# Layer-0 input loading: eight resident x tiles with one semaphore each, placed in the tap and score buffers

A Trainium2 kernel in raw Bass, reviewed for correctness before it was run.

## The reference

~~~python
import math
import jax, jax.numpy as jnp
from jax import lax
import numpy as np
D_MODEL = 1024
BATCH = 1
SEQ = 1024
DEPTH = 2
D_MIX = D_MODEL
HEAD_DIM = 64
D_M = D_MIX // 4
M_HEADS = D_M // HEAD_DIM
M_CHUNK = 64
D_A = D_MIX // 4
A_HEADS = D_A // HEAD_DIM
IDX_HEADS = 4
IDX_DIM = 64
TOPK_MAX = 256
Q_BLOCK = 128
D_S = D_MIX // 2
S_HEADS = D_S // HEAD_DIM
S_GROUPS = 2
S_STATE = 128
S_CONV = 4
S_CHUNK = 64
CONV_DIM = D_S + 2 * S_GROUPS * S_STATE
ROPE_THETA = 500000.0
ROPE_DIM = HEAD_DIM // 4
D_FF = -(-8 * D_MODEL // (3 * 256)) * 256
EPS = 1e-6
N_IN = (4 * D_M + 2 * M_HEADS) + (3 * D_A + IDX_HEADS * IDX_DIM + IDX_DIM + IDX_HEADS) + (D_S + CONV_DIM + S_HEADS)
kernel_name = "hymba_style_mlstm_dsa_ssd_hybrid"
def _split_points():
    sizes = (D_M, D_M, D_M, D_M, M_HEADS, M_HEADS,
             D_A, D_A, D_A, IDX_HEADS * IDX_DIM, IDX_DIM, IDX_HEADS,
             D_S, CONV_DIM, S_HEADS)
    return [int(v) for v in np.cumsum(sizes)[:-1]]
def rms_norm(x, w):
    xf = x.astype(jnp.float32)
    y = xf * lax.rsqrt(jnp.mean(xf * xf, axis=-1, keepdims=True) + EPS)
    return (y * w.astype(jnp.float32)).astype(x.dtype)
def rope_partial(x, positions):
    half = ROPE_DIM // 2
    inv_freq = jnp.power(jnp.float32(ROPE_THETA), -jnp.arange(half, dtype=jnp.float32) / half)
    ang = positions.astype(jnp.float32)[..., None] * inv_freq
    cos = jnp.cos(ang)[:, :, None, :]
    sin = jnp.sin(ang)[:, :, None, :]
    x1 = x[..., :half].astype(jnp.float32)
    x2 = x[..., half:ROPE_DIM].astype(jnp.float32)
    rot = jnp.concatenate([x1 * cos - x2 * sin, x2 * cos + x1 * sin], axis=-1).astype(x.dtype)
    return jnp.concatenate([rot, x[..., ROPE_DIM:]], axis=-1)
def mlstm_chunkwise(q, k, v, i_pre, f_pre):
    B, S, H, d = q.shape
    L = M_CHUNK
    nc = S // L
    f32 = jnp.float32
    def to_chunks(t):
        t = t.reshape(B, nc, L, H, *t.shape[3:])
        return jnp.moveaxis(t, (1, 3), (0, 2))
    qc = to_chunks(q.astype(f32) * (d ** -0.5))
    kc = to_chunks(k.astype(f32))
    vc = to_chunks(v.astype(f32))
    ic = to_chunks(i_pre.astype(f32))
    lfc = to_chunks(jax.nn.log_sigmoid(f_pre.astype(f32)))
    causal = jnp.tril(jnp.ones((L, L), dtype=bool))
    def step(carry, inp):
        C, n, m = carry
        qb, kb, vb, ib, lfb = inp
        b = jnp.cumsum(lfb, axis=-1)
        log_d = jnp.where(causal, b[..., :, None] - b[..., None, :] + ib[..., None, :], -jnp.inf)
        m_inter = b + m[..., None]
        m_t = jnp.maximum(m_inter, jnp.max(log_d, axis=-1))
        s = jnp.einsum('bhtd,bhsd->bhts', qb, kb) * jnp.exp(log_d - m_t[..., None])
        scale = jnp.exp(m_inter - m_t)
        num = (jnp.einsum('bhts,bhsd->bhtd', s, vb)
               + scale[..., None] * jnp.einsum('bhtd,bhde->bhte', qb, C))
        den = jnp.sum(s, axis=-1) + scale * jnp.einsum('bhtd,bhd->bht', qb, n)
        h = num / jnp.maximum(jnp.abs(den), jnp.exp(-m_t))[..., None]
        b_last = b[..., -1]
        log_w = b_last[..., None] - b + ib
        m_new = jnp.maximum(b_last + m, jnp.max(log_w, axis=-1))
        w = jnp.exp(log_w - m_new[..., None])
        decay = jnp.exp(b_last + m - m_new)
        C_new = decay[..., None, None] * C + jnp.einsum('bhs,bhsd,bhse->bhde', w, kb, vb)
        n_new = decay[..., None] * n + jnp.einsum('bhs,bhsd->bhd', w, kb)
        return (C_new, n_new, m_new), h
    init = (jnp.zeros((B, H, d, d), f32), jnp.zeros((B, H, d), f32), jnp.zeros((B, H), f32))
    _, hc = lax.scan(step, init, (qc, kc, vc, ic, lfc))
    return jnp.moveaxis(hc, (0, 2), (1, 3)).reshape(B, S, H, d)
def dsa_attention(q, k, v, q_idx, k_idx, w_idx):
    B, S, H, d = q.shape
    top_k = min(TOPK_MAX, S // 4)
    nb = S // Q_BLOCK
    f32 = jnp.float32
    key_pos = jnp.arange(S)
    k_idx_f = k_idx.astype(f32)
    def blocks(t):
        return jnp.moveaxis(t.reshape(B, nb, Q_BLOCK, *t.shape[2:]), 1, 0)
    def one_block(inp):
        qb, qib, wb, qpos = inp
        dots = jnp.einsum('bthd,bsd->bths', qib.astype(f32), k_idx_f) * (IDX_DIM ** -0.5)
        score = jnp.einsum('bth,bths->bts', wb.astype(f32), jax.nn.relu(dots))
        causal = key_pos[None, :] <= qpos[:, None]
        score = jnp.where(causal[None], score, -jnp.inf)
        _, sel = lax.top_k(score, top_k)
        valid = sel <= qpos[None, :, None]
        k_sel = jax.vmap(lambda kk, ii: kk[ii])(k, sel)
        v_sel = jax.vmap(lambda vv, ii: vv[ii])(v, sel)
        logits = jnp.einsum('bthd,btkhd->bthk', qb.astype(f32), k_sel.astype(f32)) * (d ** -0.5)
        logits = jnp.where(valid[:, :, None, :], logits, -jnp.inf)
        p = jax.nn.softmax(logits, axis=-1)
        return jnp.einsum('bthk,btkhd->bthd', p, v_sel.astype(f32))
    out = lax.map(one_block, (blocks(q), blocks(q_idx), blocks(w_idx),
                              jnp.arange(S).reshape(nb, Q_BLOCK)))
    return jnp.moveaxis(out, 0, 1).reshape(B, S, H, d)
def ssd_chunked(x, dt, A, Bh, Ch):
    B, S, H, P = x.shape
    N = Bh.shape[-1]
    L = S_CHUNK
    nc = S // L
    def to_chunks(t):
        return jnp.moveaxis(t.reshape(B, nc, L, *t.shape[2:]), 1, 0)
    causal = jnp.tril(jnp.ones((L, L), dtype=bool))
    def step(state, inp):
        xb, dtb, Bb, Cb = inp
        acum = jnp.cumsum(dtb * A, axis=1)
        seg = jnp.where(causal[None, :, :, None], acum[:, :, None, :] - acum[:, None, :, :], -jnp.inf)
        scores = jnp.einsum('bthn,bshn->btsh', Cb, Bb) * jnp.exp(seg)
        y_intra = jnp.einsum('btsh,bshp->bthp', scores, xb * dtb[..., None])
        y_inter = jnp.einsum('bthn,bhpn->bthp', Cb, state) * jnp.exp(acum)[..., None]
        a_last = acum[:, -1]
        w = jnp.exp(a_last[:, None, :] - acum) * dtb
        state_new = (state * jnp.exp(a_last)[..., None, None]
                     + jnp.einsum('bshn,bsh,bshp->bhpn', Bb, w, xb))
        return state_new, y_intra + y_inter
    init = jnp.zeros((B, H, P, N), jnp.float32)
    _, yc = lax.scan(step, init, (to_chunks(x), to_chunks(dt), to_chunks(Bh), to_chunks(Ch)))
    return jnp.moveaxis(yc, 0, 1).reshape(B, S, H, P)
def ssd_mixer(xbc_raw, z, dt_raw, conv_w, conv_b, dt_bias, a_log, d_skip, norm_w):
    B, S, _ = xbc_raw.shape
    f32 = jnp.float32
    xbc = lax.conv_general_dilated(
        xbc_raw, conv_w[:, None, :], window_strides=(1,), padding=[(S_CONV - 1, 0)],
        dimension_numbers=('NWC', 'WIO', 'NWC'), feature_group_count=CONV_DIM) + conv_b
    xbc = jax.nn.silu(xbc.astype(f32))
    xs, Bm, Cm = jnp.split(xbc, [D_S, D_S + S_GROUPS * S_STATE], axis=-1)
    xs = xs.reshape(B, S, S_HEADS, HEAD_DIM)
    rep = S_HEADS // S_GROUPS
    Bh = jnp.repeat(Bm.reshape(B, S, S_GROUPS, S_STATE), rep, axis=2)
    Ch = jnp.repeat(Cm.reshape(B, S, S_GROUPS, S_STATE), rep, axis=2)
    dt = jax.nn.softplus(dt_raw.astype(f32) + dt_bias.astype(f32))
    A = -jnp.exp(a_log.astype(f32))
    y = ssd_chunked(xs, dt, A, Bh, Ch) + d_skip.astype(f32)[:, None] * xs
    gated = y.reshape(B, S, D_S) * jax.nn.silu(z.astype(f32))
    out = rms_norm(gated.reshape(B, S, S_GROUPS, D_S // S_GROUPS), norm_w.reshape(S_GROUPS, -1))
    return out.reshape(B, S, D_S)
def hybrid_layer(x, positions, norm_w, w_in, gate_b, m_norm_w, conv_w, conv_b,
                 dt_bias, a_log, d_skip, s_norm_w, w_out, w_gate, w_up, w_down):
    B, S, _ = x.shape
    h = rms_norm(x, norm_w[0])
    proj = h @ w_in
    (mq, mk, mv, mo, mi, mf, aq, ak, av, iq, ik, iw, sz, sxbc, sdt) = jnp.split(proj, _split_points(), axis=-1)
    def heads(t, n):
        return t.reshape(B, S, n, -1)
    hm = mlstm_chunkwise(heads(mq, M_HEADS), heads(mk, M_HEADS), heads(mv, M_HEADS),
                         mi + gate_b[:M_HEADS], mf + gate_b[M_HEADS:])
    hm = rms_norm(hm, m_norm_w.reshape(M_HEADS, HEAD_DIM)).reshape(B, S, D_M)
    hm = (jax.nn.sigmoid(mo.astype(jnp.float32)) * hm).astype(x.dtype)
    aq_r = rope_partial(heads(aq, A_HEADS), positions)
    ak_r = rope_partial(heads(ak, A_HEADS), positions)
    iq_r = rope_partial(heads(iq, IDX_HEADS), positions)
    ik_r = rope_partial(ik[:, :, None, :], positions)[:, :, 0, :]
    ha = dsa_attention(aq_r, ak_r, heads(av, A_HEADS), iq_r, ik_r, iw * (IDX_HEADS ** -0.5))
    ha = ha.reshape(B, S, D_A).astype(x.dtype)
    hs = ssd_mixer(sxbc, sz, sdt, conv_w, conv_b, dt_bias, a_log, d_skip, s_norm_w).astype(x.dtype)
    mix = jnp.concatenate([hm, ha, hs], axis=-1) @ w_out
    x = x + rms_norm(mix, norm_w[1])
    h = rms_norm(x, norm_w[2])
    ff = (jax.nn.silu(h @ w_gate) * (h @ w_up)) @ w_down
    return x + rms_norm(ff, norm_w[3])
def setup_inputs(seed: int = 0) -> dict:
    key = jax.random.key(seed)
    ks = jax.random.split(key, 18)
    f32 = jnp.float32
    nrm = lambda k, shape, s: jax.random.normal(k, shape, f32) * s
    x = jax.random.normal(ks[0], (BATCH, SEQ, D_MODEL), f32)
    positions = jnp.broadcast_to(jnp.arange(SEQ, dtype=jnp.int32), (BATCH, SEQ))
    norm_w = 1.0 + nrm(ks[1], (DEPTH, 4, D_MODEL), 0.02)
    w_in = nrm(ks[2], (DEPTH, D_MODEL, N_IN), D_MODEL ** -0.5)
    i_bias = nrm(ks[3], (DEPTH, M_HEADS), 0.1)
    f_bias = jax.random.uniform(ks[4], (DEPTH, M_HEADS), f32, 3.0, 6.0)
    mlstm_gate_bias = jnp.concatenate([i_bias, f_bias], axis=-1)
    mlstm_norm_w = 1.0 + nrm(ks[5], (DEPTH, D_M), 0.02)
    conv_w = nrm(ks[6], (DEPTH, S_CONV, CONV_DIM), S_CONV ** -0.5)
    conv_b = nrm(ks[7], (DEPTH, CONV_DIM), 0.02)
    dt0 = jnp.exp(jax.random.uniform(ks[8], (DEPTH, S_HEADS), f32, math.log(1e-3), math.log(1e-1)))
    dt_bias = dt0 + jnp.log(-jnp.expm1(-dt0))
    a_log = jnp.log(jax.random.uniform(ks[9], (DEPTH, S_HEADS), f32, 1.0, 16.0))
    d_skip = 1.0 + nrm(ks[10], (DEPTH, S_HEADS), 0.1)
    ssd_norm_w = 1.0 + nrm(ks[11], (DEPTH, D_S), 0.02)
    w_out = nrm(ks[12], (DEPTH, D_MIX, D_MODEL), D_MIX ** -0.5)
    w_gate = nrm(ks[13], (DEPTH, D_MODEL, D_FF), D_MODEL ** -0.5)
    w_up = nrm(ks[14], (DEPTH, D_MODEL, D_FF), D_MODEL ** -0.5)
    w_down = nrm(ks[15], (DEPTH, D_FF, D_MODEL), D_FF ** -0.5)
    return {"x": x, "positions": positions, "norm_w": norm_w, "w_in": w_in,
            "mlstm_gate_bias": mlstm_gate_bias, "mlstm_norm_w": mlstm_norm_w,
            "conv_w": conv_w, "conv_b": conv_b, "dt_bias": dt_bias, "a_log": a_log,
            "d_skip": d_skip, "ssd_norm_w": ssd_norm_w, "w_out": w_out,
            "w_gate": w_gate, "w_up": w_up, "w_down": w_down}
def reference(x, positions, norm_w, w_in, mlstm_gate_bias, mlstm_norm_w, conv_w, conv_b,
              dt_bias, a_log, d_skip, ssd_norm_w, w_out, w_gate, w_up, w_down):
    for l in range(DEPTH):
        x = hybrid_layer(x, positions, norm_w[l], w_in[l], mlstm_gate_bias[l], mlstm_norm_w[l],
                         conv_w[l], conv_b[l], dt_bias[l], a_log[l], d_skip[l], ssd_norm_w[l],
                         w_out[l], w_gate[l], w_up[l], w_down[l])
    return x
_drawn_inputs = setup_inputs
def setup_inputs(seed=0):
    import zlib
    import numpy as np
    out = dict(_drawn_inputs(seed))
    spreads = {}
    factors = {}
    for name, (base, spread) in spreads.items():
        noise = np.random.default_rng([zlib.crc32(name.encode()), seed]).standard_normal(out[name].shape)
        drawn = base * np.exp(spread * noise) if base else spread * noise
        out[name] = __import__('jax').numpy.asarray(drawn.astype(out[name].dtype))
    for name, factor in factors.items():
        out[name] = (out[name] * factor).astype(out[name].dtype)
    return out
~~~

## The kernel before

This version passed the check below.

Parts that the change does not touch are left out, as marked.

~~~python
from contextlib import ExitStack
import numpy as np
import concourse.bass as bass
from concourse import mybir
F32 = mybir.dt.float32
F32R = mybir.dt.float32r
F16 = mybir.dt.float16
BF16 = mybir.dt.bfloat16
U8 = mybir.dt.uint8
I32 = mybir.dt.int32
ACT = mybir.ActivationFunctionType
ALU = mybir.AluOpType
AX = mybir.AxisListType
P = 128
D = 1024
S = 1024
DEPTH = 2
KT = D // P
NT = S // P
PLACES = 4
ROWS = 2
HALF = 512
HD = 64
MH = 4
AH = 4
SH = 8
SG = 2
DFF = 2816
FB = DFF // 256
TOPK = 256
EPS = 1e-6
NEG = -1e30
KEPT = 6
EARLY = 8
U_EARLY = 22
U_LATE = 27
TWO_PI_PARTS = (6.28125, 0.0019350051879882812, 3.0198e-07)
C_MQ, C_MK, C_MV, C_MO = 0, 256, 512, 768
C_MI, C_MF = 1024, 1028
C_AQ, C_AK, C_AV = 1032, 1288, 1544
C_IQ, C_IK, C_IW = 1800, 2056, 2120
C_SZ, C_XBC, C_DT = 2124, 2636, 3660
N_IN = 3668
U_SM, U_IK, U_IQ, U_AK, U_AV, U_AQ = 0, 1, 2, 4, 6, 8
U_XBC, U_SZ, U_MO, U_MQ, U_MK, U_MV = 10, 18, 22, 24, 26, 28
N_PROJ = 30
UNIT_COL = {}
# ... lines 48 to 51 left out
R_I, R_F, R_DT, R_IW = 0, 32, 64, 96
W_X, W_B, W_C, W_Z, W_MO, W_MQ, W_MK, W_MV = 0, 4, 6, 8, 12, 14, 16, 18
NW = 20
N_FORMS = 14 + 18 * (FB - 1) + 4
WO_ORDER = (2, 3, 0, 1, 4, 5, 6, 7)
WO_POOL = 5
K_ID, K_TRI, K_NEG, K_ROT, K_SEL, K_PAIR, K_RST, K_FRQ = 0, 128, 256, 384, 512, 1536, 1792, 2816
N_CONST = 2817
# ... lines 60 to 87 left out
def build(nc, x, positions, norm_w, w_in, gate_b, m_norm_w, conv_w, conv_b, dt_bias, a_log, d_skip, s_norm_w,
          w_out, w_gate, w_up, w_down, table, out):
    rot = nc.dram_tensor("rot_scratch", [2, P, S], F32).ap()
    spill = nc.dram_tensor("proj_scratch", [NW, P, S], F32).ap()
    xmid = nc.dram_tensor("xmid_scratch", [S, D], F32).ap()
    ctx = ExitStack()
    with ctx:
        def sb(name, shape, dt=F32, stack=ctx):
            return stack.enter_context(nc.sbuf_tensor(name, shape, dt))
        signals = {}
        def sig(name, per_layer):
            if name not in signals:
                signals[name] = Signal(ctx.enter_context(nc.semaphore(name)), per_layer)
            return signals[name]
        ps = ctx.enter_context(nc.psum_tensor("ps", [P, 8, HALF], F32))
# ... lines 103 to 117 left out
        KB = 1024
        act_hi = [at(32 * KB * h, f"act_hi{h}", [P, KT, HALF], F32R) for h in range(2)]
        act_lo = [at(32 * KB * h + 16 * KB, f"act_lo{h}", [P, KT, HALF], F32R) for h in range(2)]
        RAW, SPLIT, CONST = 64 * KB, 72 * KB, 88 * KB
# ... lines 122 to 128 left out
        NROW = CONST + 10784
        nrow = [at(NROW + 4 * KB * s, f"nrow{s}", [P, D]) for s in range(2)]
        MIX = NROW + 8 * KB
        CHUNKS = MIX + 8 * KB + 2496
# ... lines 133 to 135 left out
        def after(name, shape, dt=F32):
            t = at(top[0], name, shape, dt)
            n = (4 if dt != U8 else 1) * int(np.prod(shape[1:]))
            top[0] += -(-n // 32) * 32
            return t
        mrow = after("mrow", [P, S])
        arow = after("arow", [P, S])
# ... lines 143 to 149 left out
        assert top[0] == CHUNKS
        tap = [after(f"tap{k}", [P, S]) for k in range(4)]
        score = after("score", [P, sum(width)])
        avr = after("avr", [P, NT, AH * HD])
        aq = after("aq", [P, 2, S])
        ak = after("ak", [P, 2, S])
        iq = after("iq", [P, 2, S])
        stage = [after(f"stage{s}", [P, 3 + S]) for s in range(2)]
        ik = after("ik", [P, S])
        smr = after("smr", [P, S])
        ties = after("ties", [P, sum(width[2:])], U8)
        kth = after("kth", [P, NT - 2])
        held = after("held", [P, NT - 2])
        TAIL = CHUNKS + 101536
# ... lines 164 to 185 left out
        KEEP = top[0]
# ... lines 187 to 190 left out
        ROOM = [CHUNKS + 10 * KB * i for i in range(4)]
        PADS = [r + 8 * KB for r in ROOM]
        BEHIND = CHUNKS + 40 * KB
# ... lines 194 to 196 left out
        QUADS = BEHIND + 16 * KB
        normed_q = [[at(QUADS, "normed00", [P, 4, HALF]), at(QUADS + 8 * KB, "normed01", [P, 4, HALF])],
                    [at(MIX, "normed10", [P, 4, HALF]), at(CONST, "normed11", [P, 4, HALF])]]
        RINGS = QUADS + 16 * KB
# ... lines 201 to 214 left out
        hlo = at(BEHIND + 8 * KB, "hlo", [P, 2, S], F32R)
        yacc = [at(p, f"yacc{t}", [P, D]) for t, p in enumerate(
            (CONST, CONST + 4 * KB, QUADS + 12 * KB, QUADS + 8 * KB, QUADS + 4 * KB, QUADS, MIX, MIX + 4 * KB))]
        resid = [at(ROOM[t // 2] + 4 * KB * (t % 2), f"resid{t}", [P, D])[:, :] for t in range(NT)]
        square = at(KEEP, "square", [P, D])
        nrow_e = [at(KEEP + 8 * KB + 4 * KB * s, f"nrow_e{s}", [P, D]) for s in range(2)]
        def hi_tile(t, k0, k1):
            return act_hi[t // 4][:, k0:k1, (t % 4) * P:(t % 4 + 1) * P]
        def lo_tile(t, k0, k1):
            return act_lo[t // 4][:, k0:k1, (t % 4) * P:(t % 4 + 1) * P]
        def const(k, n):
            return cst[:, k - P:k - P + n]
        const_in = sig("const_in", 0)
        rot_step = sig("rot_step", 0)
        rot_act = sig("rot_act", 0)
        ident_in = sig("ident_in", 0)
        cs_in = sig("cs_in", 32)
        cleared = sig("cleared", 4)
        n1_in = sig("n1_in", 16)
        bcol_in = sig("bcol_in", 16 * 3)
        par_in = sig("par_in", 16 * 7)
        sm_in = sig("sm_in", 16 * 4)
        xa_in = [sig(f"xa_in{s}", 16 * 2) for s in range(4)]
        a_stat = sig("a_stat", 3 * NT)
        a_xn = sig("a_xn", NT)
        a_hi = sig("a_hi", NT)
        raw_in = [sig("raw_in0", 16 * 14), sig("raw_in1", 16 * 16)]
        w_hi = sig("w_hi", N_PROJ)
        w_lo = sig("w_lo", N_PROJ)
        half_pj = sig("half_pj", 2 * N_PROJ)
        half_ev = sig("half_ev", 2 * N_PROJ)
        spilled = [sig(f"spilled{s}", 16 * 10) for s in range(2)]
        aux_names = [("norm", t) for t in range(NT)] + ["iw", "cw", ("rope", 0), "cum", ("rope", 1), "gbrow", ("rope", 2), "arow"]
        for _m, _n, _after in ((0, 10, ("rope", 3)), (10, 10, ("rope", 4)), (20, 12, ("av", 0))):
            aux_names += [("idx", _m + _i) for _i in range(_n)] + [_after]
        aux_names += ["mcol", ("av", 1), ("rope", 5), ("rope", 6)]
        aux_at = {name: i for i, name in enumerate(aux_names)}
        n_aux = len(aux_names)
        aux_full = [sig(f"aux_full{s}", (n_aux + 1 - s) // 2) for s in range(2)]
        aux_free = [sig(f"aux_free{s}", (n_aux + 1 - s) // 2) for s in range(2)]
        rows_v = sig("rows_v", 12)
        rows_a = sig("rows_a", 5)
        act_fin = sig("act_fin", 2)
        rope_v = sig("rope_v", 3 * 3)
# ... lines 259 to 273 left out
        def pair(raw_t):
            return raw_t[:, :].rearrange("p (k n) -> p k n", n=2 * P)
        def weight_part(raw_t, k_half, unit):
            return pair(raw_t)[:, 4 * k_half:4 * k_half + 4, unit * P:(unit + 1) * P]
        WEIGHT_SUM = {1: ((0, 1), (1, 1), ALU.subtract), 2: ((0, 0), (1, 1), ALU.add), 3: ((1, 0), (0, 0), ALU.subtract),
                      4: ((1, 0), (1, 1), ALU.add), 6: ((0, 0), (0, 1), ALU.add)}
        WEIGHT_PART = {0: (1, 1), 5: (0, 0)}
        TOKEN_SUM = {0: ((0, 0), (0, 1), ALU.add), 2: ((0, 0), (1, 1), ALU.add), 4: ((0, 1), (1, 1), ALU.subtract),
                     5: ((1, 0), (1, 1), ALU.add), 6: ((1, 0), (0, 0), ALU.subtract)}
        TOKEN_PART = {1: (0, 0), 3: (1, 1)}
        SUMMED = {1: 1, 2: 2, 3: 3, 4: 4, 6: 5}
        PRODUCT_BANK = (0, 1, 2, 3, 0, 1, 2)
        DRAINED = {1: 2, 2: 4, 3: 6, 4: 7, 5: 9, 6: 10}
        FIRST = -7
        PIECES = ((0, 1), (0, 0), (1, 0), (1, 1))
        def aux(name):
            i = aux_at[name]
            s = i % 2
            return s, i // 2, ps[:, 2 + 2 * s:4 + 2 * s, :].rearrange("p a b -> p (a b)")
        def raw_wait(u):
            return 16 * (u // 2) if u % 2 == 0 else 16 * ((u + 1) // 2 + 1)
        def unit_psum(u):
            return ps[:, 2 * (u % 2):2 * (u % 2) + 2, :].rearrange("p a b -> p (a b)")
        def tiles(ap):
            return ap.rearrange("p (k n) -> p k n", n=P)
        w_in_v = w_in.rearrange("l (k p) n -> l p k n", p=P)
        rate = small[:, 8:16]
# ... lines 301 to 340 left out
        def evict_small(act, L, half):
# ... lines 342 to 346 left out
            act.activation(smr[:, cols], ps[:, half, :], ACT.Identity, bias=bcol[:, 0:1]).then_inc(half_ev.sem, 1)
        def norm_stat(act, L, t, src, junk, s):
            act.activation(junk, src, ACT.Square, accum_out=small[:, s:s + 1]).then_inc(a_stat.sem, 1)
            act.wait_ge(*a_stat(L, 3 * t + 1))
# ... lines 351 to 353 left out
        def norm_hi(act, L, t):
            s, n, bank = aux(("norm", t))
            act.wait_ge(*aux_full[s](L, n + 1))
            act.activation(hi_tile(t, 0, KT), tiles(bank), ACT.Copy).then_inc(a_hi.sem, 1)
        def normalise(v, L, t, dst, src, s):
            v.wait_ge(*a_stat(L, 3 * t + 3))
            v.scalar_tensor_tensor(out=dst, in0=src, scalar=small[:, s + 2:s + 3], in1=(nrow_e if L else nrow)[1][:, :],
                                   op0=ALU.mult, op1=ALU.mult).then_inc(a_xn.sem, 1)
        def norm_lo(v, L, t):
            s, n, bank = aux(("norm", t))
            v.wait_ge(*a_hi(L, t + 1))
            v.tensor_tensor(lo_tile(t, 0, KT), tiles(bank), hi_tile(t, 0, KT).bitcast(F32), ALU.subtract).then_inc(aux_free[s].sem, 1)
        def layer(L):
            def copied(name):
                s, n, _ = aux(name)
                return aux_free[s](L, n + 1)
            def projected(u, half=1):
                return half_pj(L, u + 2 * half + 1 if u < 2 else 2 * u + half + 1)
            def evicted(u, half=1):
                return half_ev(L, u + 2 * half + 1 if u < 2 else 2 * u + half + 1)
            rope_tiles = [(U_IK, ik[:, :]), (U_IQ, iq[:, 0]), (U_IQ + 1, iq[:, 1]), (U_AK, ak[:, 0]), (U_AK + 1, ak[:, 1]),
                          (U_AQ, aq[:, 0]), (U_AQ + 1, aq[:, 1])]
            rope_of = {u: i for i, (u, _) in enumerate(rope_tiles)}
# ... lines 377 to 385 left out
            heads = lambda a, n: a.rearrange("p (h n) -> p h n", n=n)
            lg, pt, oatt = [iq[:, 0], iq[:, 1]], [ik[:, :], smw[:, :, :].rearrange("p k n -> p (k n)")], [cosf[:, 0:AH * HD], cosf[:, AH * HD:2 * AH * HD]]
            mx, nb, sm_, rs = 32, 36, 40, 48
            N_PAIRS = NT * AH
# ... lines 390 to 396 left out
            c_bias = sig("c_bias", N_PAIRS)
            c_exp = sig("c_exp", N_PAIRS)
            c_turn = sig("c_turn", N_PAIRS)
            c_pt = sig("c_pt", N_PAIRS)
            c_pv = sig("c_pv", N_PAIRS)
            c_out = sig("c_out", 2 * NT)
            c_cat = sig("c_cat", NT)
            c_hi = sig("c_hi", NT)
            c_lo = sig("c_lo", NT - KEPT)
            c_kept = sig("c_kept", KEPT)
            dots = lambda m: pair23 if m >= 4 * AH else ps[:, 2 + m % 2, :]
            kept = lambda c: tiles(score[:, sbase[c]:sbase[c] + 2 * P] if c else sinf[:, HALF:HALF + 2 * P])
            x_in = out if L else x
            def cos_sin(engine):
                if L:
                    engine.wait_ge(*cs_in(L, 32))
                else:
                    engine.wait_ge(rot_act.sem, 2)
                    engine.wait_ge(rot_step.sem, 9)
            ang, turns, half_sin = aq[:, 0], aq[:, 1], ak[:, 0]
            N_STAT = 48
            def a_sync(sp):
                def x_tile(t):
                    if t >= 4:
                        sp.wait_ge(*aux_full[aux(("norm", t - 4))[0]](L, aux(("norm", t - 4))[1] + 1))
                    sp.dma_start(tap[t % 4][:, :], x_in[t * P:(t + 1) * P, :]).then_inc(xa_in[t % 4].sem, 16)
                if L == 0:
                    sp.dma_start(ident[:, :], table[:, 0:P]).then_inc(ident_in.sem, 16)
                    x_tile(0)
                    x_tile(1)
                    sp.dma_start(nrow[1][:, :], row(L, norm_w)[:, 0].broadcast_to([P, D])).then_inc(n1_in.sem, 16)
                    x_tile(2)
                    x_tile(3)
                    small_weights(sp, L)
                    load_unit(sp, L, 1)
                    for t in range(4, NT):
                        x_tile(t)
                    sp.dma_start(cst[:, :], table[:, P:]).then_inc(const_in.sem, 16)
                    sp.dma_start(smr[:, :].bitcast(I32), positions.broadcast_to([P, S])).then_inc(const_in.sem, 16)
                    load_unit(sp, L, 2)
                    parameters(sp, L)
                else:
                    s, n, _ = aux(("norm", 1))
                    sp.wait_ge(*aux_full[s](L, n + 1))
                    sp.dma_start(cst[:, :], table[:, P:]).then_inc(const_in.sem, 16)
                    sp.wait_ge(*f_lo(L - 1, N_FORMS))
                sp.dma_start(cwr[0:4, :], row(L, conv_w)[0]).then_inc(par_in.sem, 16)
                sp.dma_start(cwr[4:5, :], row(L, conv_b)).then_inc(par_in.sem, 16)
                sp.dma_start(cwr[5:8, :], row(L, conv_w)[0, 0:3]).then_inc(par_in.sem, 16)
                if L:
                    sp.wait_ge(*a_xn(L, NT))
                    sp.dma_start(cosf[:, :], rot[0]).then_inc(cs_in.sem, 16)
                    sp.dma_start(sinf[:, :], rot[1]).then_inc(cs_in.sem, 16)
                for u in range(3, N_PROJ):
                    sp.wait_ge(*w_lo(L, u - 1))
                    load_unit(sp, L, u)
                    if L == 0 and u == U_AQ:
                        sp.wait_ge(rot_act.sem, 2)
# ... lines 455 to 469 left out
            def a_gpsimd(pool):
# ... lines 471 to 473 left out
                else:
                    for t in (2, 3):
                        s, n, _ = aux(("norm", t))
                        pool.wait_ge(*aux_full[s](L, n + 1))
                pool.memset(stage[0][:, 0:3], 0.0).then_inc(cleared.sem, 1)
                pool.memset(stage[1][:, 0:3], 0.0).then_inc(cleared.sem, 1)
# ... lines 480 to 483 left out
                def rotate(i):
# ... lines 485 to 490 left out
                    pool.wait_ge(*copied(("rope", i)))
                    pool.tensor_tensor(tap[3][:, :], tap[3][:, :], sinf[:, :], ALU.mult).then_inc(rope_p.sem, 1)
                    pool.wait_ge(*rope_p(L, n + 2))
                    pool.tensor_tensor(dst, dst, tap[3][:, :], ALU.add).then_inc(rope_p.sem, 1)
                def conv_sum(j):
                    pool.wait_ge(*taps(L, 4 * j + 2))
                    pool.tensor_tensor(tap[0][:, :], tap[0][:, :], tap[1][:, :], ALU.add).then_inc(conv.sem, 1)
                    pool.wait_ge(*taps(L, 4 * j + 4))
                    pool.tensor_tensor(tap[2][:, :], tap[2][:, :], tap[3][:, :], ALU.add).then_inc(conv.sem, 1)
                    pool.wait_ge(*conv(L, 3 * j + 2))
                    pool.tensor_tensor(tap[0][:, :], tap[0][:, :], tap[2][:, :], ALU.add).then_inc(conv.sem, 1)
                if L == 0:
                    first_lo(pool, L, 0)
# ... lines 504 to 515 left out
            def a_scalar(act):
# ... lines 517 to 520 left out
                def evac(u, half):
                    cols = slice(half * HALF, (half + 1) * HALF)
                    if u == U_SM:
                        if half or not L:
                            evict_small(act, L, half)
                        return
                    v = u - 2
                    if half == 0:
# ... lines 529 to 531 left out
                        elif v in (U_AV, U_AV + 1):
                            s, n, _ = aux(("av", v - U_AV))
                            act.wait_ge(*aux_full[s](L, n + 1))
                        elif v >= U_XBC:
                            act.wait_ge(*spilled[v % 2](L, 16 * ((v - U_XBC) // 2 + 1)))
# ... lines 537 to 547 left out
                def rope_copy(i):
                    s, n, bank = aux(("rope", i))
                    act.wait_ge(*aux_full[s](L, n + 1))
                    if i >= 1:
                        act.wait_ge(*(rope_v(L, 3 * i) if i <= 3 else rope_p(L, 3 * (i - 3))))
                    act.activation(tap[3][:, :], bank, ACT.Copy).then_inc(aux_free[s].sem, 1)
                def columns(name, dst, src):
                    s, n, bank = aux(name)
                    act.wait_ge(*aux_full[s](L, n + 1))
                    act.activation(dst, src(bank), ACT.Copy).then_inc(aux_free[s].sem, 1)
                def spill_unit(u):
                    j = u - U_XBC
                    act.dma_start(spill[j], stage[u % 2][:, 3:]).then_inc(spilled[u % 2].sem, 16)
                def conv_silu(u):
                    act.wait_ge(*conv(L, 3 * (u - U_XBC) + 3))
                    act.activation(stage[u % 2][:, 3:], tap[0][:, :], ACT.Silu).then_inc(csilu.sem, 1)
                    act.wait_ge(*csilu(L, u - U_XBC + 1))
                    spill_unit(u)
                def conv_taps(u):
                    act.wait_ge(*evicted(u))
                    if u == U_XBC:
                        act.wait_ge(*copied("cw"))
                        act.wait_ge(*cleared(L, 4))
                        act.wait_ge(*rope_p(L, 12))
                        act.wait_ge(*acc(L, NT * AH))
                    for k in range(4):
                        act.activation(tap[k][:, :], stage[u % 2][:, k:k + S], ACT.Identity,
                                       bias=convc[:, u - U_XBC, 4:5] if k == 3 else 0.0,
                                       scale=convc[:, u - U_XBC, k:k + 1]).then_inc(taps.sem, 1)
                if L == 0:
                    act.preload_act_table_set("natural_log_exp_and_others")
                    for t in range(NT + 2):
                        if t < NT:
                            act.wait_ge(*xa_in[t % 4](L, 16 * (t // 4 + 1)))
                            if t >= 4:
                                act.wait_ge(*a_xn(L, t - 3))
                            norm_stat(act, L, t, tap[t % 4][:, :], ik[:, :], N_STAT + 3 * (t % 4))
                        if t >= 2:
                            norm_hi(act, L, t - 2)
                        if t in (4, 6):
                            first_hi(act, L, t // 2 - 2)
                def whole(u):
                    evac(u, 0)
                    evac(u, 1)
                    if u + 2 < N_PROJ:
                        hi(u + 2)
                def relu(m):
                    s, n, bank = aux(("idx", m))
                    w = width[m // AH]
                    act.wait_ge(*aux_full[s](L, n + 1))
                    if m >= 2:
                        act.wait_ge(*acc(L, m - 1))
                    act.activation(tap[m % 2][:, 0:w], bank[:, 0:w], ACT.Relu).then_inc(aux_free[s].sem, 1)
                def extras(v):
                    if v in rope_of and v > U_IQ + 1:
                        rope_copy(rope_of[v])
                    if v in (U_AV, U_AV + 1):
                        columns(("av", v - U_AV), avr[:, :, P * (v - U_AV):P * (v - U_AV + 1)], tiles)
# ... lines 606 to 628 left out
                def gate_columns():
                    s, n, bank = aux("iw")
                    act.wait_ge(*aux_full[s](L, n + 1))
                    act.activation(iwc[:, :, :], tiles(bank)[:, :, R_IW:R_IW + AH], ACT.Copy)
                    act.activation(gpre, bank.rearrange("p (c q r) -> p c q r", q=4, r=32)[:, :, 0:3, 0:8], ACT.Copy)\
# ... lines 634 to 639 left out
                def gate_rows():
                    s, n, bank = aux("arow")
                    act.wait_ge(*aux_full[s](L, n + 1))
                    act.activation(arow[32:32 + SH, :], bank[0:SH, :], ACT.Copy)
                    act.activation(arow[0:SH, :], bank[0:SH, :], ACT.Copy).then_inc(aux_free[s].sem, 1)
# ... lines 645 to 647 left out
                def gate_decays():
                    s, n, bank = aux("mcol")
                    act.wait_ge(*rows_v(L, 12))
                    act.activation(scol[:, :, 2, :], scol[:, :, 2, :], ACT.Exp).then_inc(rows_a.sem, 1)
# ... lines 652 to 737 left out
            def a_tensor(pe):
# ... lines 739 to 757 left out
                def take(name):
                    s, n, bank = aux(name)
                    if n >= 1:
                        pe.wait_ge(*aux_free[s](L, n))
                    return s, bank
                def swap_halves(i):
                    u, _ = rope_tiles[i]
                    s, bank = take(("rope", i))
                    pe.wait_ge(*evicted(u))
                    for half in range(2):
                        mm = pe.matmul(ps[:, 2 + 2 * s + half, :], const(K_ROT, P),
                                       stage[u % 2][:, 3 + half * HALF:3 + (half + 1) * HALF], start=True, stop=True)
                    mm.then_inc(aux_full[s].sem, 1)
                def turn(name, src):
                    s, bank = take(name)
                    for j in range(NT):
                        mm = pe.transpose(tiles(bank)[:, j], src[:, j * P:(j + 1) * P], ident[:, :])
                    mm.then_inc(aux_full[s].sem, 1)
                def cumulate():
                    s, bank = take("cum")
                    pe.wait_ge(*rows_v(L, 6))
                    pe.matmul(bank[:, 0:96], const(K_TRI, P), csrc.rearrange("p c r -> p (c r)"), start=True, stop=True)\
                      .then_inc(aux_full[s].sem, 1)
                def gate_rows(name, src, w):
                    s, bank = take(name)
                    pe.wait_ge(*rows_v(L, 8))
                    for c in range(NT):
                        mm = pe.matmul(bank[0:w, c * P:(c + 1) * P], src[:, c], ident[:, :], start=True, stop=True)
                    mm.then_inc(aux_full[s].sem, 1)
                def gate_columns():
                    s, bank = take("mcol")
# ... lines 789 to 791 left out
                        pe.matmul(bank[:, MH * c:MH * (c + 1)], mrow[0:MH, c * P:(c + 1) * P], ident[0:MH, 0:MH], start=True, stop=True)
                    for h in range(MH):
                        pe.matmul(bank[:, 32 + 16 * h:48 + 16 * h], const(K_SEL + P * h, P)[0:MH], mpl,
                                  start=True, stop=True)
                    for h in range(SH):
                        pe.matmul(bank[:, 96 + 8 * h:104 + 8 * h], const(K_SEL + P * h, P)[0:SH],
                                  arow[0:SH, P - 1::P], start=True, stop=True)
                    for p in range(2):
                        mm = pe.matmul(bank[:, 160 + 8 * p:168 + 8 * p], const(K_PAIR + P * p, P)[0:MH], dec_row,
                                       start=True, stop=True)
                    mm.then_inc(aux_full[s].sem, 1)
                def conv_columns():
                    s, bank = take("cw")
                    pe.wait_ge(*par_in(L, 16 * 7))
                    for j in range(KT):
                        mm = pe.matmul(bank[:, 8 * j:8 * j + 8], cwr[0:8, j * P:(j + 1) * P], ident[0:8, 0:8], start=True, stop=True)
                    mm.then_inc(aux_full[s].sem, 1)
                if L == 0:
                    pe.wait_ge(ident_in.sem, 16)
                def normed(t):
                    pe.wait_ge(*a_xn(L, t + 1))
                    turn(("norm", t), yacc[t][:, :] if L else tap[t % 4][:, :])
                if L == 0:
                    for t in range(6):
                        normed(t)
                    quarter(0, 0)
                    quarter(0, 1)
                    normed(6)
                    normed(7)
                    quarter(1, 0)
                    quarter(1, 1)
                else:
                    pe.wait_ge(*y_add(L - 1, 2 + NT * FB - 1))
                    pe.wait_ge(*copied(("norm", 2)))
                    pe.wait_ge(*copied(("norm", 3)))
                    quarter(0, 0)
                    normed(5)
                    quarter(0, 1)
                    normed(6)
                    quarter(1, 0)
                    normed(7)
                    quarter(1, 1)
                pe.wait_ge(*copied(("norm", NT - 1)))
                pe.wait_ge(*copied(("norm", NT - 2)))
                for u in range(2):
                    quarter(u, 2)
                    quarter(u, 3)
                pe.wait_ge(const_in.sem, 32 + 16 * L)
                pe.wait_ge(*evicted(0))
                turn("iw", smr[:, :])
                conv_columns()
                project(2)
# ... lines 844 to 848 left out
                def index_pair(m):
                    c, h = divmod(m, AH)
                    two = [take(("idx", m + i)) for i in range(2)]
                    for b0 in range(0, width[c], HALF):
                        b1 = min(b0 + HALF, width[c])
                        for i, (s, bank) in enumerate(two):
                            mm = pe.matmul(bank[:, b0:b1], iq[HD * i:HD * (i + 1), h // 2, c * P:(c + 1) * P],
                                           ik[HD * i:HD * (i + 1), b0:b1], start=True, stop=True)
                            if b1 == width[c]:
                                mm.then_inc(aux_full[s].sem, 1)
                def extras(v):
                    if v in rope_of and v > U_IQ + 1:
                        swap_halves(rope_of[v])
                    if v in (U_AV, U_AV + 1):
                        pe.wait_ge(*evicted(v))
                        turn(("av", v - U_AV), stage[v % 2][:, 3:])
                def logits(m):
                    c, h = divmod(m, AH)
# ... lines 867 to 944 left out
            def a_vector(v):
                def angles():
                    v.wait_ge(const_in.sem, 32)
                    v.tensor_copy(ang, smr[:, :].bitcast(I32)).then_inc(rot_step.sem, 1)
                    v.wait_ge(rot_step.sem, 1)
                    v.tensor_scalar(ang, ang, const(K_FRQ, 1), None, ALU.mult).then_inc(rot_step.sem, 1)
                    v.wait_ge(rot_step.sem, 2)
                    v.tensor_scalar(turns, ang, float(1 / (2 * np.pi)), 12582912.0, ALU.mult, ALU.add).then_inc(rot_step.sem, 1)
                    v.wait_ge(rot_step.sem, 3)
                    v.tensor_scalar(turns, turns, 12582912.0, None, ALU.subtract).then_inc(rot_step.sem, 1)
                    for i, part in enumerate(TWO_PI_PARTS):
                        v.wait_ge(rot_step.sem, 4 + i)
                        v.scalar_tensor_tensor(out=ang, in0=turns, scalar=-part, in1=ang,
                                               op0=ALU.mult, op1=ALU.add).then_inc(rot_step.sem, 1)
                    v.wait_ge(rot_step.sem, 7)
                    v.tensor_scalar(ang, ang, 3.1415925, -3.1415925, ALU.min, ALU.max).then_inc(rot_step.sem, 1)
                    v.tensor_copy(below[:, :], const(K_NEG, P))
                    v.tensor_copy(unit_b[:, :], ident[:, :])
                    v.tensor_scalar(minus_b[:, :], ident[:, :], -1.0, None, ALU.mult)
                if L == 0:
                    v.wait_ge(*n1_in(L, 16))
                    for t in range(NT + 2):
                        if t < NT:
                            normalise(v, L, t, tap[t % 4][:, :], tap[t % 4][:, :], N_STAT + 3 * (t % 4))
                        if t >= 2:
                            norm_lo(v, L, t - 2)
                    angles()
                    v.wait_ge(rot_act.sem, 3)
                    v.tensor_scalar(cosf[:, :], half_sin, -2.0, 1.0, ALU.mult, ALU.add).then_inc(rot_step.sem, 1)
                cos_sin(v)
                v.wait_ge(*par_in(L, 16 * 7))
                step = [0]
                def then(ins):
                    ins.then_inc(rows_v.sem, 1)
                    step[0] += 1
                    v.wait_ge(*rows_v(L, step[0]))
                def rope_first(i):
                    u, dst = rope_tiles[i]
                    v.wait_ge(*evicted(u))
                    v.tensor_tensor(dst, stage[u % 2][:, 3:], cosf[:, :], ALU.mult).then_inc(rope_v.sem, 1)
                def rope_rest(i):
                    u, dst = rope_tiles[i]
                    v.wait_ge(*copied(("rope", i)))
                    v.tensor_tensor(tap[3][:, :], tap[3][:, :], sinf[:, :], ALU.mult).then_inc(rope_v.sem, 1)
                    v.wait_ge(*rope_v(L, 3 * i + 2))
                    v.tensor_tensor(dst, dst, tap[3][:, :], ALU.add).then_inc(rope_v.sem, 1)
                def gate_logs():
                    pre = gpre[:, :, 1:3, :]
# ... lines 993 to 1009 left out
                def gate_sums():
                    s, n, bank = aux("cum")
                    cum = bank[:, 0:96].rearrange("p (c r) -> p c r", r=12)
                    v.wait_ge(*aux_full[s](L, n + 1))
                    v.tensor_copy(gsrc[:, :, 32:32 + MH], cum[:, :, 0:MH])
                    then(v.tensor_tensor(gcol[:, :, 0, :], gpre[:, :, 0, 0:MH], cum[:, :, 0:MH], ALU.subtract))
                    v.tensor_copy(scol[:, :, 0, :], cum[:, :, MH:MH + SH]).then_inc(aux_free[s].sem, 1)
                    then(v.tensor_copy(gsrc[:, :, 0:MH], gcol[:, :, 0, :]))
                def gate_maxima():
                    s, n, bank = aux("gbrow")
                    v.wait_ge(*aux_full[s](L, n + 1))
                    then(v.tensor_copy(start_row[:, P::P], bank[32:32 + MH, P - 1:S - P:P]))
                    then(v.tensor_tensor_scan(mrow[0:MH, :], start_row, bank[0:MH, :], 0.0, ALU.add, ALU.max))
# ... lines 1023 to 1026 left out
                def gate_decays():
                    s, n, bank = aux("mcol")
                    v.wait_ge(*aux_full[s](L, n + 1))
                    mcol = bank[:, 0:32].rearrange("p (c h) -> p c h", h=MH)
                    ends = bank[:, 32:96].rearrange("p (h w) -> p w h", w=2 * NT)
# ... lines 1032 to 1052 left out
                for m in range(NT * AH):
                    c, h = divmod(m, AH)
                    sc = score[:, sbase[c]:sbase[c] + width[c]]
                    v.wait_ge(*copied(("idx", m)))
                    src = tap[m % 2][:, 0:width[c]]
                    if h == 0:
                        v.tensor_scalar(sc, src, iwc[:, c, 0:1], None, ALU.mult).then_inc(acc.sem, 1)
# ... lines 1060 to 1065 left out
                for c in range(NT):
                    diag = score[:, sbase[c] + c * P:sbase[c] + width[c]]
                    v.wait_ge(*acc(L, (c + 1) * AH))
                    v.tensor_tensor(diag, diag, const(K_NEG, P), ALU.add).then_inc(masked.sem, 1)
# ... lines 1070 to 1122 left out
                FIRST = 32 - EARLY + 1
# ... lines 1124 to 1220 left out
            SCALED = (0, 1, 4, 5, 7, 6)
# ... lines 1222 to 1240 left out
            EARLIER, LAST = slice(0, 3 * P), slice(3 * P, 4 * P)
            EVERY = slice(0, HALF)
# ... lines 1243 to 1289 left out
            M_SS, M_RS, S_SS, S_RS = 32, 36, 40, 44
            DEN = 48
# ... lines 1292 to 1295 left out
            def b_sync(sp):
# ... lines 1297 to 1300 left out
                def load_w_out(k):
                    if k == 7:
                        sp.wait_ge(*wo_lo_p(L, 1))
                    sp.dma_start(wo_raw(k), row(L, w_out)[0, k * P:(k + 1) * P, :]).then_inc(wo_in[k].sem, 16)
                def x_tile(t):
                    if t >= 2:
                        sp.wait_ge(*x_out[t % 2](L, 16 * (t // 2)))
                        sp.wait_ge(*d_xn(L, t - 1))
                    sp.dma_start(xres[t % 2][:, :], x_in[t * P:(t + 1) * P, :]).then_inc(xr_in[t % 2].sem, 16)
                load_chunk(1)
                load_chunk(2)
# ... lines 1312 to 1827 left out
            STAT_X, STAT_Y = 64, 76
            N = L + 1
# ... lines 1830 to 1881 left out
            def e_gpsimd(pool):
# ... lines 1883 to 1943 left out
                for t in range(NT):
                    pool.wait_ge(*e_yn(L, t + 1))
                    pool.wait_ge(*e_in[t % 2](L, 16 * (NT // 2)))
                    pool.tensor_tensor(resid[t], resid[t], yacc[t][:, :], ALU.add).then_inc(e_x.sem, 1)
                    if N < DEPTH and t in (5, 6):
                        first_lo(pool, N, t - 5)
# ... lines 1950 to 2058 left out
            def e_tensor(pe):
# ... lines 2060 to 2079 left out
                def down(k, f, slots, place, turning=False):
                    def turn_next(t):
# ... lines 2082 to 2087 left out
                        for j in range(NT):
                            mm = pe.transpose(tiles(bank)[:, j], yacc[t][:, j * P:(j + 1) * P], ident[:, :])
                        mm.then_inc(aux_full[s].sem, 1)
                    pe.wait_ge(*f_lo(L, f + 4))
                    pe.wait_ge(*h_lo(L, 4 * k + 4))
# ... lines 2093 to 2134 left out
            def e_vector(v):
# ... lines 2136 to 2172 left out
                def add_tile(k, t, place):
                    v.wait_ge(*y_ps(L, NT * k + t + 1))
                    if t == 0:
                        v.wait_ge(*y_add(L, NT * k + 2))
                    v.tensor_tensor(yacc[t][:, :], yacc[t][:, :], place(t), ALU.add).then_inc(y_add.sem, 1)
                def drain_up(k, f0, i):
                    drain(up_t, i, f0 + i, up_item(k))
# ... lines 2180 to 2277 left out
_INS = ["x", "positions", "norm_w", "w_in", "mlstm_gate_bias", "mlstm_norm_w", "conv_w", "conv_b", "dt_bias", "a_log",
        "d_skip", "ssd_norm_w", "w_out", "w_gate", "w_up", "w_down"]
def kernel(**inputs):
# ... lines 2281 to 2287 left out
    for name, a in host.items():
        arrays[f"in_{name}"] = a
        args.append(nc.dram_tensor(f"in_{name}", a.shape, mybir.dt.from_np(a.dtype), kind="ExternalInput").ap())
    out = nc.dram_tensor("out", (S, D), F32, kind="ExternalOutput").ap()
# ... lines 2292 to 2295 left out
~~~

## The change

At the start of layer 0, all eight 128-row tiles of x are loaded without waiting for the transposes of earlier tiles. The first four keep their places in `tap[0..3]`. The last four go into the first 4096 columns of `score`, which has no other use until the index scores are accumulated. Each tile gets its own completion semaphore, so every load can be in flight at once and the norm pipeline is not held up by the sync queue.

~~~diff
--- before.py
+++ after.py
@@ -233,9 +233,9 @@
         n1_in = sig("n1_in", 16)
         bcol_in = sig("bcol_in", 16 * 3)
         par_in = sig("par_in", 16 * 7)
         sm_in = sig("sm_in", 16 * 4)
-        xa_in = [sig(f"xa_in{s}", 16 * 2) for s in range(4)]
+        xa_in = [sig(f"xa_in{t}", 0) for t in range(NT)]
         a_stat = sig("a_stat", 3 * NT)
         a_xn = sig("a_xn", NT)
         a_hi = sig("a_hi", NT)
         raw_in = [sig("raw_in0", 16 * 14), sig("raw_in1", 16 * 16)]
@@ -414,24 +414,22 @@
                     engine.wait_ge(rot_act.sem, 2)
                     engine.wait_ge(rot_step.sem, 9)
             ang, turns, half_sin = aq[:, 0], aq[:, 1], ak[:, 0]
             N_STAT = 48
+            def x_place(t):
+                return tap[t][:, :] if t < 4 else score[:, (t - 4) * D:(t - 3) * D]
             def a_sync(sp):
                 def x_tile(t):
-                    if t >= 4:
-                        sp.wait_ge(*aux_full[aux(("norm", t - 4))[0]](L, aux(("norm", t - 4))[1] + 1))
-                    sp.dma_start(tap[t % 4][:, :], x_in[t * P:(t + 1) * P, :]).then_inc(xa_in[t % 4].sem, 16)
+                    sp.dma_start(x_place(t), x_in[t * P:(t + 1) * P, :]).then_inc(xa_in[t].sem, 16)
                 if L == 0:
                     sp.dma_start(ident[:, :], table[:, 0:P]).then_inc(ident_in.sem, 16)
                     x_tile(0)
                     x_tile(1)
                     sp.dma_start(nrow[1][:, :], row(L, norm_w)[:, 0].broadcast_to([P, D])).then_inc(n1_in.sem, 16)
-                    x_tile(2)
-                    x_tile(3)
+                    for t in range(2, NT):
+                        x_tile(t)
                     small_weights(sp, L)
                     load_unit(sp, L, 1)
-                    for t in range(4, NT):
-                        x_tile(t)
                     sp.dma_start(cst[:, :], table[:, P:]).then_inc(const_in.sem, 16)
                     sp.dma_start(smr[:, :].bitcast(I32), positions.broadcast_to([P, S])).then_inc(const_in.sem, 16)
                     load_unit(sp, L, 2)
                     parameters(sp, L)
@@ -577,12 +575,12 @@
                 if L == 0:
                     act.preload_act_table_set("natural_log_exp_and_others")
                     for t in range(NT + 2):
                         if t < NT:
-                            act.wait_ge(*xa_in[t % 4](L, 16 * (t // 4 + 1)))
+                            act.wait_ge(*xa_in[t](L, 16))
                             if t >= 4:
                                 act.wait_ge(*a_xn(L, t - 3))
-                            norm_stat(act, L, t, tap[t % 4][:, :], ik[:, :], N_STAT + 3 * (t % 4))
+                            norm_stat(act, L, t, x_place(t), ik[:, :], N_STAT + 3 * (t % 4))
                         if t >= 2:
                             norm_hi(act, L, t - 2)
                         if t in (4, 6):
                             first_hi(act, L, t // 2 - 2)
@@ -809,9 +807,9 @@
                 if L == 0:
                     pe.wait_ge(ident_in.sem, 16)
                 def normed(t):
                     pe.wait_ge(*a_xn(L, t + 1))
-                    turn(("norm", t), yacc[t][:, :] if L else tap[t % 4][:, :])
+                    turn(("norm", t), yacc[t][:, :] if L else x_place(t))
                 if L == 0:
                     for t in range(6):
                         normed(t)
                     quarter(0, 0)
@@ -964,9 +962,9 @@
                 if L == 0:
                     v.wait_ge(*n1_in(L, 16))
                     for t in range(NT + 2):
                         if t < NT:
-                            normalise(v, L, t, tap[t % 4][:, :], tap[t % 4][:, :], N_STAT + 3 * (t % 4))
+                            normalise(v, L, t, x_place(t), x_place(t), N_STAT + 3 * (t % 4))
                         if t >= 2:
                             norm_lo(v, L, t - 2)
                     angles()
                     v.wait_ge(rot_act.sem, 3)
~~~

## The check

The check is the build for the chip, then a run in the instruction-level simulator with its race detector on. The run must end, and the outputs must be finite and agree with the reference within bounds. The ways it can end:

A. it passes
B. a data race: two accesses to the same memory (SBUF, PSUM or DRAM) that nothing orders, a PSUM bank conflict among them
C. a semaphore race: a wait that different increments can meet, or an increment or clear that is not ordered with a wait and can change what the wait sees
D. deadlock or hang: instructions wait on each other for ever, whether the build finds the cycle, the simulator stops, or the run times out
E. NaN or inf turns up in an output or on the way
F. wrong values: finite, but they differ from the reference by more than the check allows
G. a read of memory that was never written or still holds another tile's data, or an access out of bounds
H. the build refuses the kernel: no space, an operand or instruction that the hardware rules do not allow, or a check of the builder such as low-precision accumulation
I. the chip stops the program with an error

## The review, before the run

**Size and placement.** `width` is not shown, but the layer-1 waits confirm the layout. The Pool waits for norm 2 and 3 before it clears `stage`. `yacc[2]` and `yacc[3]` lie at CHUNKS+69632 and CHUNKS+65536. With widths of 128·(c+1), `score` has 4608 columns, occupies CHUNKS+16384 to +34816, and puts `stage[0]` at +67584, which overlaps exactly those two tiles. `x_place(7)` ends at column 4096, so it is in bounds. The four taps end where `score` starts, so the eight tiles are disjoint.

**Order on each tile.**
- The DMA increments `xa_in[t]` by 16, and ScalarE waits for `xa_in[t](L, 16)` before its Square.
- VectorE waits for `a_stat(L, 3 * t + 3)` and normalises in place.
- TensorE waits for `a_xn(L, t + 1)` and transposes.
- All three compute sites and the DMA now use `x_place`, so none still points at `tap[t % 4]`.

**Reuse of stat columns.** `N_STAT + 3 * (t % 4)` still cycles over four sets. `act.wait_ge(*a_xn(L, t - 3))` is kept for t >= 4, so tile t-4 has been normalised before its columns are overwritten.

**Semaphores.** Keeping four semaphores with two loads in flight on each would have let one load's increments meet the other's wait. The Trainium skill's DMA page calls for one semaphore per in-flight slot, and there are now eight with one DMA each. A per-layer count of 0 is right because both the loads and the waits sit under `L == 0`. `Signal` itself is hidden: if its call checked n against the per-layer count, the build would stop. The other zero-count signals shown use `.sem` directly, so nothing shown tests this. Four more semaphores must also fit; the visible lists leave room.

**Later writers of the borrowed memory.** The first index score is written into `score` by VectorE after `copied(("idx", m))`. That comes through ScalarE's relu from a TensorE product issued after all norm transposes. VectorE has also passed `a_hi(L, 8)` in `norm_lo`. The taps are next written by `rope_copy`, `relu` or `conv_taps`, all behind later TensorE work. Both reuses are ordered.

**The removed sync-queue waits.** The old `aux_full` waits also delayed the loads of `cst`, `smr`, unit 2, the parameters and `cwr`. Their upstream work was only the x, identity and `nrow[1]` loads, statistics, normalisation and transposes for tiles 0 to 3, and `norm_hi` and `norm_lo` of tiles 0 and 1.
- `cst` ends at NROW, below `nrow`.
- `smr` is separate from `ik`, the junk output of the Square.
- Unit 2 goes to raw slot 0, whose semaphore starts with that unit; unit 0 arrives through `sm_in`.
- A `cwr` aliased to `ik` would already have raced with the Squares of tiles 4 to 7, which the old waits did not cover.

**Least trust: hidden aliases inside `score`.** `cwr` and `start_row` are declared in lines left out. In layer 1, the branch ahead of the `cwr` load waits for `aux_full` of norm 1 and `f_lo(L - 1, N_FORMS)`. The `score` range then holds `resid` tiles, which those waits do not release, so `cwr` should lie elsewhere. The two remaining Pool clears are not visible. A clear landing in `score` would now race with tiles 4 to 7, but in layer 1 it would have to be ordered against `resid` too, so this is unlikely.

**Deadlock.** The sync queue loses waits and gains none. Its visible x loads depend on no compute engine.

**Numerics and uninitialised reads.** The same values pass through the same operations. Every byte read of a tile is written by its DMA. Layer 1 takes the unchanged `yacc` path.

Chances: A 87%, B 5%, C 1%, D 1%, E 1%, F 1%, G 1%, H 3%, I 0%.

Forecast: A

## The result

The version passed the check. It also gave the right result on a Trainium2 chip.

## An earlier try

An earlier version of this change failed with a semaphore race:

~~~text
SemaphoreRace: Activation (I-308) waits for semaphore $110 xa_in0 >= 16, which can be met by SP (I-53) (incremented it to 16) and also by SP (I-58) (incremented it to 32): on hardware the wait may pass after either.
~~~

From that version to this one:

~~~diff
--- before.py
+++ after.py
@@ -228,19 +228,19 @@
         rot_step = sig("rot_step", 0)
         rot_act = sig("rot_act", 0)
         ident_in = sig("ident_in", 0)
         cs_in = sig("cs_in", 32)
         cleared = sig("cleared", 4)
         n1_in = sig("n1_in", 16)
         bcol_in = sig("bcol_in", 16 * 3)
         par_in = sig("par_in", 16 * 7)
         sm_in = sig("sm_in", 16 * 4)
-        xa_in = [sig(f"xa_in{s}", 16 * 2) for s in range(4)]
+        xa_in = [sig(f"xa_in{t}", 0) for t in range(NT)]
         a_stat = sig("a_stat", 3 * NT)
         a_xn = sig("a_xn", NT)
         a_hi = sig("a_hi", NT)
         raw_in = [sig("raw_in0", 16 * 14), sig("raw_in1", 16 * 16)]
         w_hi = sig("w_hi", N_PROJ)
         w_lo = sig("w_lo", N_PROJ)
         half_pj = sig("half_pj", 2 * N_PROJ)
         half_ev = sig("half_ev", 2 * N_PROJ)
         spilled = [sig(f"spilled{s}", 16 * 10) for s in range(2)]
@@ -413,19 +413,19 @@
                 else:
                     engine.wait_ge(rot_act.sem, 2)
                     engine.wait_ge(rot_step.sem, 9)
             ang, turns, half_sin = aq[:, 0], aq[:, 1], ak[:, 0]
             N_STAT = 48
             def x_place(t):
                 return tap[t][:, :] if t < 4 else score[:, (t - 4) * D:(t - 3) * D]
             def a_sync(sp):
                 def x_tile(t):
-                    sp.dma_start(x_place(t), x_in[t * P:(t + 1) * P, :]).then_inc(xa_in[t % 4].sem, 16)
+                    sp.dma_start(x_place(t), x_in[t * P:(t + 1) * P, :]).then_inc(xa_in[t].sem, 16)
                 if L == 0:
                     sp.dma_start(ident[:, :], table[:, 0:P]).then_inc(ident_in.sem, 16)
                     x_tile(0)
                     x_tile(1)
                     sp.dma_start(nrow[1][:, :], row(L, norm_w)[:, 0].broadcast_to([P, D])).then_inc(n1_in.sem, 16)
                     for t in range(2, NT):
                         x_tile(t)
                     small_weights(sp, L)
                     load_unit(sp, L, 1)
@@ -570,19 +570,19 @@
                         act.wait_ge(*acc(L, NT * AH))
                     for k in range(4):
                         act.activation(tap[k][:, :], stage[u % 2][:, k:k + S], ACT.Identity,
                                        bias=convc[:, u - U_XBC, 4:5] if k == 3 else 0.0,
                                        scale=convc[:, u - U_XBC, k:k + 1]).then_inc(taps.sem, 1)
                 if L == 0:
                     act.preload_act_table_set("natural_log_exp_and_others")
                     for t in range(NT + 2):
                         if t < NT:
-                            act.wait_ge(*xa_in[t % 4](L, 16 * (t // 4 + 1)))
+                            act.wait_ge(*xa_in[t](L, 16))
                             if t >= 4:
                                 act.wait_ge(*a_xn(L, t - 3))
                             norm_stat(act, L, t, x_place(t), ik[:, :], N_STAT + 3 * (t % 4))
                         if t >= 2:
                             norm_hi(act, L, t - 2)
                         if t in (4, 6):
                             first_hi(act, L, t // 2 - 2)
                 def whole(u):
                     evac(u, 0)
~~~

## Which parts matter

Each of these was run through the same check:

- the change without its part at lines 237 to 237 (from `xa_in = [sig(f"xa_in{s}", 16 * 2) for s in range(4)]`) of the kernel before: was refused by the build ("IndexError: list index out of range /   line 2251, in together: @block.sync /   line 2254, in _: sync(sp)")
- the change without its part at lines 581 to 584 (from `act.wait_ge(*xa_in[t % 4](L, 16 * (t // 4 + 1)))`) of the kernel before: deadlocked ("DeadlockException: Deadlock detected! / simulate(): machine quiescent with 24 timeline(s) still parked — deadlock: /   core 0 I-1106: parked on SemWait { wait: SyncWait { sync_type: semaphore, id: 119, ant_name: Some("a_xn"), wait_mode: sem_ge_imm, wait_value: Some(5), wait_reg: None }, receive_overhead_ns: 12 }")

## Why

**Completion semaphores.** This is the place the earlier try decides. It had the same placement and the same removed wait, but kept `xa_in[t % 4]`. It failed with "waits for semaphore $110 xa_in0 >= 16, which can be met by SP (I-53) (incremented it to 16) and also by SP (I-58) (incremented it to 32)". On `xa_in0`, only trip t = 0 waits for 16. SP issues x0, x1, `nrow[1]`, x2, x3, x4, so the load five places after x0 is x4, which fits I-53 and I-58.

The kernel before shared those four semaphores safely because of `sp.wait_ge(*aux_full[aux(("norm", t - 4))[0]]...)`. That wait held load t until tile t-4 had been transposed. The transpose follows `a_xn`, which follows `a_stat`, which follows ScalarE's wait on the first load. For the x tiles the wait therefore guarded two things: the tap against being overwritten, and the semaphore against a second increment before its first wait had passed. `x_place` replaces the first guard, and `sig(f"xa_in{t}", 0) for t in range(NT)` replaces the second. Each semaphore now receives a single 16 and is waited on at 16.

**The parts must move together.** With the list left at four entries, the build stopped with "IndexError: list index out of range" in the sync block. `xa_in[t]` reaches index 4 in `x_tile(4)`.

With ScalarE's old lines kept, the run deadlocked. In code order:
- ScalarE's trip t = 4 waits for 32 on `xa_in[0]` before its `norm_stat`. Only one load now adds 16 there, so it parks.
- VectorE's `normalise` of tile 4 waits for `a_stat` 15 before it increments `a_xn`, and ScalarE never gets there. `a_xn` stays at 4.
- TensorE, past `normed(0)` to `normed(3)`, reaches `pe.wait_ge(*a_xn(L, t + 1))` with t = 4 and waits for 5. This is the visible wait that matches the parked `a_xn` value 5 in the message.

ScalarE holds VectorE, and VectorE holds TensorE.

**Tile data.** Load, Square, in-place scaling and transpose all name `x_place(t)`. They are chained by `xa_in[t]`, `a_stat` and `a_xn`. If TensorE or VectorE had kept `tap[t % 4]`, tiles 4 to 7 would use tiles 0 to 3's memory. Not run.

**Borrowed score memory.** Four tiles of 1024 columns end at 4096. With widths of 128·(c+1), `score` has 4608 columns. The first index score is written after `copied(("idx", m))`, whose TensorE product follows every norm transpose. The race detector found no conflicting access.

**Statistic columns.** They still cycle over four sets. `act.wait_ge(*a_xn(L, t - 3))` keeps tile t's Square behind tile t-4's scaling.

**Not settled.** No timing is shown, so nothing says whether the earlier loads shorten the run. No run isolates the `x_place` changes on TensorE and VectorE or the removed sync wait by itself.

## On a chip

This version also gave the right result on a Trainium2 chip, so the simulator's pass was borne out there. One good run does not cover every DMA arrival order. The code's rule of one load and one wait value per `xa_in` semaphore keeps a tile's wait from being met by another load's increments in any such order, which agrees with the Trainium skill's DMA page, where two DMAs in flight on one semaphore can let a wait pass before the first has fully landed.

## The review in hindsight

The forecast of A was right. The deciding step was "Keeping four semaphores with two loads in flight on each would have let one load's increments meet the other's wait", followed by the count of eight semaphores with one DMA each. The earlier try failed in exactly that way, with a race on `xa_in0`.

The check that "All three compute sites and the DMA now use `x_place`" was also worth making. No run tests it: the run with ScalarE's lines left unchanged is explained by its old wait for 32, which stands before tile 4's Square would have used the old place.

The doubts the review kept open were whether a per-layer count of 0 works when called, whether four more semaphores fit, and whether a hidden buffer in the `score` range would conflict. The passing run closed them for this kernel. The review could have said why the old four-semaphore form was safe, namely that the removed `aux_full` wait also ordered the second increment behind the first wait. That is a gap in explanation and not an error.

## What to carry to other kernels

When a wait is removed so that loads can run ahead, list everything it ordered, including the buffer it kept from being overwritten, any semaphore it kept to one load in flight, and whatever is issued behind it on the same queue. Separate buffers address the first and not the second; the earlier try had them and still failed with a semaphore race. Give each load in flight that is waited for by itself its own semaphore, as the Trainium skill's DMA page advises, and change the list length, the index and the wait value together, since the half-changed versions run here gave an index error and a wait for a count that never came.
